# A change to a kernel

A Trainium2 kernel in raw Bass. Each change is traced through the code before it is run; then its result is given, and at the end why.

## The inputs

From the reference program:

~~~python
D_MODEL = 1024
BATCH = 1
SEQ = 256
DEPTH = 2
HEAD_DIM = 64
ATT_WIDTH = D_MODEL // 2
ATT_HEADS = ATT_WIDTH // HEAD_DIM
SG_WIDTH = D_MODEL // 4
SG_GROUPS = 4
SG_GROUP_DIM = SG_WIDTH // SG_GROUPS
CONV_WIDTH = D_MODEL // 4
MIX_WIDTH = ATT_WIDTH + SG_WIDTH + CONV_WIDTH
Q_OFF = 0
K_OFF = Q_OFF + ATT_WIDTH
V_OFF = K_OFF + ATT_WIDTH
SGU_OFF = V_OFF + ATT_WIDTH
SGV_OFF = SGU_OFF + SG_WIDTH
CA_OFF = SGV_OFF + SG_WIDTH
CG_OFF = CA_OFF + CONV_WIDTH
IN_COLS = CG_OFF + CONV_WIDTH
MOBA_BLOCK = 256
MOBA_TOPK = 3
Q_CHUNK = 128
SG_CHUNK = 128
CONV_TAPS = 31
ROPE_THETA = 10000.0
N_EXPERTS = 16
N_EXPERT_GROUPS = 4
EXPERTS_PER_GROUP = N_EXPERTS // N_EXPERT_GROUPS
TOP_K = 2
D_EXPERT = D_MODEL // 2
LN_EPS = 1e-5
NEG = -1e30
DEEPNORM_ALPHA = (2.0 * DEPTH) ** 0.25
DEEPNORM_BETA = (8.0 * DEPTH) ** -0.25
kernel_name = "hymba_moba_gmlp_conformer_grouped_moe"
_drawn_inputs = setup_inputs
def setup_inputs(seed: int = 0) -> dict:
    key = jax.random.key(seed)
    ks = jax.random.split(key, 24)
    f32 = jnp.float32
    nrm = lambda k, shape, sc: jax.random.normal(k, shape, f32) * sc
    gain = lambda k, shape: 1.0 + 0.02 * jax.random.normal(k, shape, f32)
    return {
        "x": jax.random.normal(ks[0], (BATCH, SEQ, D_MODEL), f32),
        "ln_in_g": gain(ks[1], (D_MODEL,)),
        "ln_in_b": nrm(ks[2], (D_MODEL,), 0.02),
        "w_in": nrm(ks[3], (DEPTH, D_MODEL, IN_COLS), D_MODEL ** -0.5),
        "w_out": nrm(ks[4], (DEPTH, MIX_WIDTH, D_MODEL), MIX_WIDTH ** -0.5 * DEEPNORM_BETA),
        "sg_ln_g": gain(ks[5], (DEPTH, SG_WIDTH)),
        "sg_ln_b": nrm(ks[6], (DEPTH, SG_WIDTH), 0.02),
        "sg_w": nrm(ks[7], (DEPTH, SG_GROUPS, SG_CHUNK, SG_CHUNK), SG_CHUNK ** -0.5),
        "sg_b": gain(ks[8], (DEPTH, SG_GROUPS, SG_CHUNK)),
        "conv_w": nrm(ks[9], (DEPTH, CONV_TAPS, CONV_WIDTH), CONV_TAPS ** -0.5),
        "conv_b": nrm(ks[10], (DEPTH, CONV_WIDTH), 0.02),
        "conv_ln_g": gain(ks[11], (DEPTH, CONV_WIDTH)),
        "conv_ln_b": nrm(ks[12], (DEPTH, CONV_WIDTH), 0.02),
        "ln_mix_g": gain(ks[13], (DEPTH, D_MODEL)),
        "ln_mix_b": nrm(ks[14], (DEPTH, D_MODEL), 0.02),
        "w_router": nrm(ks[15], (D_MODEL, N_EXPERTS), D_MODEL ** -0.5),
        "router_bias": nrm(ks[16], (N_EXPERTS,), 0.01),
        "w_gate": nrm(ks[17], (DEPTH, N_EXPERTS, D_MODEL, D_EXPERT), D_MODEL ** -0.5),
        "w_up": nrm(ks[18], (DEPTH, N_EXPERTS, D_MODEL, D_EXPERT), D_MODEL ** -0.5),
        "w_down": nrm(ks[19], (DEPTH, N_EXPERTS, D_EXPERT, D_MODEL), D_EXPERT ** -0.5 * DEEPNORM_BETA),
        "ln_ffn_g": gain(ks[20], (DEPTH, D_MODEL)),
        "ln_ffn_b": nrm(ks[21], (DEPTH, D_MODEL), 0.02),
    }
def setup_inputs(seed=0):
    import zlib
    import numpy as np
    out = dict(_drawn_inputs(seed))
    spreads = {}
    factors = {'sg_ln_g': 14.596,
     'sg_ln_b': 17.202,
     'sg_b': 4.627,
     'conv_b': 3.012,
     'conv_ln_g': 4.413,
     'conv_ln_b': 8.0}
    for name, (base, spread) in spreads.items():
        noise = np.random.default_rng([zlib.crc32(name.encode()), seed]).standard_normal(out[name].shape)
        drawn = base * np.exp(spread * noise) if base else spread * noise
        out[name] = __import__('jax').numpy.asarray(drawn.astype(out[name].dtype))
    for name, factor in factors.items():
        out[name] = (out[name] * factor).astype(out[name].dtype)
    return out
~~~

## The kernel

This version passes the check below. Parts that the changes do not touch are left out, as marked.

~~~python
import math
from contextlib import ExitStack
import numpy as np
import concourse.bass as bass
from concourse import mybir
ALU = mybir.AluOpType
ACT = mybir.ActivationFunctionType
AX_X = mybir.AxisListType.X
F32 = mybir.dt.float32
BF16 = mybir.dt.bfloat16
I32 = mybir.dt.int32
F32R = mybir.dt.float32r
P = 128
SEQ = 256
TB = SEQ // P
D = 1024
KC = D // P
DEPTH = 2
HD = 64
HEADS = 8
ATT = HEADS * HD
SG = 256
GROUPS = 4
CV = 256
CB = CV // P
TAPS = 31
PAD = TAPS - 1
# ... lines 28 to 32 left out
PAIRS = EXPERTS // 2
SLOTS = 64
ROUNDS = SEQ // SLOTS
# ... lines 36 to 39 left out
BANK = 512
STRIP = 32
UNIT = 4096
RING = 8
SLABS = 5 + 2
PAIR_UNITS = 6
LAYER_UNITS = SLABS + PAIR_UNITS * PAIRS
SLAB_COLS = [2048, 0, 512, 1536, 1024]
GROUP = 4
TURNS = GROUP * PAIR_UNITS // RING
ITERS = PAIRS // GROUP
assert GROUP * PAIR_UNITS % RING == 0
KEEP_START, KEEP_MIX, KEEP_ROUTER, KEEP_SLOTS = 18, 6, 18, 6
TR_ACT, TR_DVE = 2 * TB, 2 * TB
T_COS, T_SIN, T_IOTA, T_TIE, T_ID, T_FOLD, T_BEFORE, T_MASK = 0, 64, 128, 192, 208, 336, 352, 480
# ... lines 55 to 60 stand in the diff
    t = np.zeros((P, T_COLS), np.float32)
    half = HD // 2
    inv = (10000.0 ** (-np.arange(half, dtype=np.float64) / half)).astype(np.float32)
    ang = np.arange(SEQ, dtype=np.float32)[:, None] * inv[None, :]
    for b in range(TB):
        t[:, T_COS + b * half:T_COS + (b + 1) * half] = np.cos(ang[b * P:(b + 1) * P].astype(np.float64))
        t[:, T_SIN + b * half:T_SIN + (b + 1) * half] = np.sin(ang[b * P:(b + 1) * P].astype(np.float64))
# ... lines 68 to 75 left out
def trunk(nc, x, ln_in_g, ln_in_b, w_in, w_out, sg_ln_g, sg_ln_b, sg_w, sg_b, conv_w, conv_b,
          conv_ln_g, conv_ln_b, ln_mix_g, ln_mix_b, w_router, router_bias, w_gate, w_up, w_down,
          ln_ffn_g, ln_ffn_b, table, out):
    with ExitStack() as ctx:
        def sb(name, shape, dt=F32):
            return ctx.enter_context(nc.sbuf_tensor(name, [P] + shape, dt))
        def sem(name):
# ... lines 83 to 88 stand in the diff
        mix_at = nc.sbuf_base - 4 * TB * D
        normal = mix
        xT_area = sb("xT_area", [KC * SEQ])
        xT = xT_area[:, :].rearrange("p (c t) -> p c t", c=KC)
        xT_at = nc.sbuf_base - 4 * KC * SEQ
        area_a = sb("area_a", [3072])
        area_a_at = nc.sbuf_base - 4 * 3072
        area_b = sb("area_b", [3072])
        area_b_at = nc.sbuf_base - 4 * 3072
        uv = sb("uv", [TB, 2 * SG])
        uv_at = nc.sbuf_base - 4 * TB * 2 * SG
        piece_area = sb("piece_area", [2 * TB * D - TB * 2 * SG])
        v_rows = mix[:, :, 0:ATT]
        glu = sb("glu", [CB, PAD + SEQ])
        conv = mix[:, 0, 0:CB * SEQ].rearrange("p (c t) -> p c t", c=CB)
        ln_par = sb("ln_par", [2, D])
# ... lines 105 to 107 left out
        sgwT = sb("sgwT", [DEPTH, GROUPS, P])
        sgbT = sb("sgbT", [DEPTH * GROUPS])
        tapsT = sb("tapsT", [CB, DEPTH * TAPS + DEPTH])
# ... lines 111 to 140 left out
        conv_sig = area_a[:, 2048:2560].rearrange("p (c t) -> p c t", c=CB)
        by_cos = [area_b[:, i * 1024:i * 1024 + 512] for i in range(2)]
        by_sin = [area_b[:, i * 1024 + 512:i * 1024 + 1024] for i in range(2)]
        qkT = area_b[:, 0:2048].rearrange("p (i c t) -> p i c t", i=2, c=HEADS // 2)
# ... lines 145 to 150 left out
        sgw_rows = area_a[:, 0:1024].rearrange("p (n s) -> p n s", n=DEPTH * GROUPS)
        taps_rows = area_a[0:DEPTH * TAPS + DEPTH, 1024:1280]
        sgb_rows = area_a[0:DEPTH * GROUPS, 1280:1408]
# ... lines 154 to 156 left out
            area_b[:, 2304 + 32 * i:2336 + 32 * i].rearrange("p (b e) -> p b e", b=TB) for i in range(5))
        x_hi = nc.alloc_sbuf_tensor_at("x_hi", [P, KC, SEQ], F32R, offset=xT_at)
        x_lo = nc.alloc_sbuf_tensor_at("x_lo", [P, KC, SEQ], F32R, offset=area_b_at)
# ... lines 160 to 165 stand in the diff
        n_hi = nc.alloc_sbuf_tensor_at("n_hi", [P, TB, D], F32R, offset=uv_at)
        n_lo = nc.alloc_sbuf_tensor_at("n_lo", [P, TB, D], F32R, offset=uv_at + 4 * TB * D)
        y_hi = nc.alloc_sbuf_tensor_at("y_hi", [P, D], F32R, offset=mix_at)
        y_lo = nc.alloc_sbuf_tensor_at("y_lo", [P, D], F32R, offset=mix_at + 4 * D)
# ... lines 170 to 175 left out
        setup_in = sem("setup_in")
        small_in = sem("small_in")
        par_in = sem("par_in")
        col_par_in = sem("col_par_in")
        out_done = sem("out_done")
        landed = [sem(f"landed{i}") for i in range(RING)]
        first_half_in = sem("first_half_in")
        used = sem("used")
        casts = sem("casts")
        pool_const = sem("pool_const")
        sgw_masked = sem("sgw_masked")
        setup_pe = sem("setup_pe")
        setup_copied = sem("setup_copied")
        norm_ready = sem("norm_ready")
# ... lines 190 to 194 left out
        tr_act = sem("tr_act")
        tr_dve = sem("tr_dve")
        sig_ready = sem("sig_ready")
        gain_step = sem("gain_step")
        gelu_ready = sem("gelu_ready")
# ... lines 200 to 204 left out
        conv_ln_done = sem("conv_ln_done")
        conv_out = sem("conv_out")
        sg_out = sem("sg_out")
        rot_products = sem("rot_products")
        rot_done = sem("rot_done")
        v0_pe = sem("v0_pe")
# ... lines 211 to 217 stand in the diff
        probT_pe = sem("probT_pe")
        prob_ready = sem("prob_ready")
# ... lines 220 to 225 stand in the diff
        w_lo_ready = sem("w_lo_ready")
        chunk_used = sem("chunk_used")
        w_rt_scaled = sem("w_rt_scaled")
# ... lines 229 to 241 left out
        class Pass:
            def __init__(self, name, used_sem, landed_sems, unit0, used0, pair0, rounds):
# ... lines 244 to 249 left out
                self.used = used_sem
                self.landed = landed_sems
# ... lines 252 to 257 left out
        for l in range(DEPTH):
            m = Pass("main", used, landed, l * LAYER_UNITS + SLABS, l * LAYER_UNITS + SLABS, l * PAIRS, 1)
            m.s = main_sems
            more_used = sem(f"more{l}_used")
            more_landed = [sem(f"more{l}_landed{i}") for i in range(RING)]
            o = Pass("more", more_used, more_landed, l * LAYER_UNITS + SLABS, RING, 0, ROUNDS - 1)
            o.s = moe_sems(f"more{l}")
            passes.append((m, o))
        def unit_at(n):
            return ring[:, n % RING, :]
        def wait_unit(pe, n):
            pe.wait_ge(landed[n % RING], 16 * (n // RING + 1))
        def bcast_row(ap1d, n):
            return ap1d.rearrange("(a n) -> a n", a=1).to_broadcast([P, n])
        block = ctx.enter_context(nc.Block())
        @block.sync
        def _(sp):
            for b in range(TB):
                sp.dma_start(h[:, b, :], x[0, b * P:(b + 1) * P, :]).then_inc(x_in[b], 16)
            sp.dma_start(tab[:, :], table[:, 0:T_BEFORE]).then_inc(table_in, 16)
            for i, (src_in, src_mix, src_ffn) in enumerate(((ln_in_g, ln_mix_g, ln_ffn_g), (ln_in_b, ln_mix_b, ln_ffn_b))):
                sp.dma_start(col_par[:, 0, i, :], src_in.rearrange("(p c) -> p c", c=KC)).then_inc(col_par_in, 16)
                sp.dma_start(col_par[:, 1::2, i, :], src_mix.rearrange("l (p c) -> p l c", c=KC)).then_inc(col_par_in, 16)
# ... lines 281 to 288 stand in the diff
                sp.dma_start(sgw_rows, sg_w.rearrange("l g t s -> t (l g) s")).then_inc(setup_in, 16)
            def load_small():
                sp.dma_start(orders, table[:, T_BEFORE:T_COLS]).then_inc(small_in, 16)
                sp.wait_ge(pool_const, 4)
                sp.dma_start(w_rt[:, :, 0:EXPERTS], w_router.rearrange("(p c) n -> p c n", c=KC)).then_inc(small_in, 16)
                sp.dma_start(r_bias[:, :], bcast_row(router_bias, EXPERTS)).then_inc(small_in, 16)
                for dst, g, s in ((sg_ln, sg_ln_g, sg_ln_b), (cv_ln, conv_ln_g, conv_ln_b)):
                    for i, src in enumerate((g, s)):
                        sp.dma_start(dst[:, :, i, :],
                                     src.rearrange("(a l) n -> a l n", a=1).to_broadcast([P, DEPTH, SG]))\
                          .then_inc(small_in, 16)
            def load_slab(l, i, n):
                if n >= RING:
                    sp.wait_ge(used, n - RING + 1)
                dst = unit_at(n).rearrange("p (c n) -> p c n", c=KC)
                if i < 5:
                    src = w_in[l].rearrange("(p c) n -> p c n", c=KC)[:, :, SLAB_COLS[i]:SLAB_COLS[i] + BANK]
                else:
# ... lines 307 to 312 stand in the diff
            def load_pairs(l, ps, pairs, rnd, it):
                for j in range(pairs):
                    first = it * (2 * GROUP) + 2 * j
                    for u in range(PAIR_UNITS):
                        k = PAIR_UNITS * j + u
                        turn = rnd * (ITERS * GROUP * PAIR_UNITS) + it * (GROUP * PAIR_UNITS)
                        sp.wait_ge(ps.used, turn + (ps.used0 + k - RING + 1))
                        half = u // 2 if u < 4 else u - 4
# ... lines 321 to 324 left out
                        src = w[:, bass.ds(first, 2), half * 2048:(half + 1) * 2048]
                        at = (ps.unit0 + k) % RING
                        sp.dma_start(ring[:, at, :].rearrange("p (e n) -> p e n", e=2), src)\
                          .then_inc(ps.landed[at], 16)
            def load_ffn_rows(l):
                sp.wait_ge(h_ready, 2 * TB * (l + 1))
                sp.dma_start(ln_par[:, 0, :], bcast_row(ln_ffn_g[l], D)).then_inc(par_in, 16)
                sp.dma_start(ln_par[:, 1, :], bcast_row(ln_ffn_b[l], D)).then_inc(par_in, 16)
            for l in range(DEPTH):
                main, more = passes[l]
                for i in range(SLABS):
                    load_slab(l, i, l * LAYER_UNITS + i)
# ... lines 337 to 345 left out
                sp.wait_ge(routed, l + 1)
                n = sp.value_load(fullest[0:1, l:l + 1], min_val=0, max_val=SEQ)
                with sp.If(n > SLOTS):
                    sp.wait_ge(used, (l + 1) * LAYER_UNITS)
                    sp.sem_inc(more.used, RING)
# ... lines 351 to 353 left out
                    sp.wait_ge(more.used, RING + (ROUNDS - 1) * PAIRS * PAIR_UNITS)
            for b in range(TB):
                sp.wait_ge(result_ready, b + 1)
                sp.dma_start(out[0, b * P:(b + 1) * P, :], h[:, b, :]).then_inc(out_done, 16)
            sp.wait_ge(out_done, 16 * TB)
        @block.tensor
        def _(pe):
            def setup():
                pe.wait_ge(setup_in, 16 * 4)
                pe.wait_ge(sgw_masked, 1)
                nt = DEPTH * TAPS + DEPTH
# ... lines 365 to 367 left out
                pe.transpose(bank[3][:, 256:256 + DEPTH * GROUPS], sgb_rows,
                             ident[0:DEPTH * GROUPS, 0:DEPTH * GROUPS]).then_inc(setup_pe, 1)
                for n in range(DEPTH * GROUPS):
                    mm = pe.transpose(bank[6 + n // 4][:, (n % 4) * P:(n % 4 + 1) * P], sgw_rows[:, n, :], ident)
                    if n % 4 == 3:
                        mm.then_inc(setup_pe, 1)
# ... lines 374 to 377 left out
            def turn(src, b):
                for half in range(2):
                    dst = bank[2 * b + half]
                    for c in range(4):
                        mm = pe.transpose(dst[:, c * P:(c + 1) * P], src[:, b, 4 * half + c::KC], ident)
# ... lines 383 to 390 left out
            def wait_xT(l, stage, b):
                pe.wait_ge(tr_act, TR_ACT * l + TB * (stage // 2) + b + 1)
                pe.wait_ge(tr_dve, TR_DVE * l + TB * (stage // 2) + b + 1)
            def block_slab(n, b, dst):
                wait_unit(pe, n)
                w = unit_at(n).rearrange("p (c n) -> p c n", c=KC)
                for c in range(KC):
                    mm = pe.matmul(dst[:, :], xT[:, c, b * P:(b + 1) * P], w[:, c, :],
                                   start=c == 0, stop=c == KC - 1)
                if b == TB - 1:
                    mm.then_inc(used, 1)
                return mm
            def product(l, i, b):
# ... lines 404 to 408 left out
                for k, (x, part) in enumerate(((x_hi, 0), (x_hi, 1), (x_lo, 0))):
                    mm = pe.matmul(bank[4 + 2 * b + n][:, :], x[:, k0, b * P:(b + 1) * P], w[:, part, :],
                                   start=k0 == 0 and k == 0, stop=k0 == KC - 1 and k == 2)
                    if k0 == KC - 1 and b == 0 and k == 0:
                        mm.then_inc(used, 1)
# ... lines 414 to 419 stand in the diff
            def experts(l, ps, pairs, rnd, it):
                s = ps.s
                pairs_before = rnd * PAIRS + it * GROUP
# ... lines 423 to 427 left out
                def landed_unit(k):
                    at = (ps.unit0 + k) % RING
                    turns = rnd * (ITERS * TURNS * 16) + it * (TURNS * 16)
                    pe.wait_ge(ps.landed[at], turns + 16 * ((ps.load0 + k) // RING + 1))
                    return ring[:, at, :]
# ... lines 433 to 451 left out
                def gate_up(j):
                    g, at = j // GROUP, (j % GROUP) * P
                    for u in range(4):
# ... lines 455 to 465 left out
                        mm.then_inc(ps.used, 1)
# ... lines 467 to 471 left out
                def down(j):
                    nth("hidT", j)
                    for u in range(2):
# ... lines 475 to 485 left out
                        mm.then_inc(ps.used, 1)
# ... lines 487 to 503 left out
                for j in range(pairs):
                    if ps.main and j == pairs - 1:
                        pe.wait_ge(routed, l + 1)
                        fullest_here = pe.value_load(fullest[0:1, l:l + 1], min_val=0, max_val=SEQ)
# ... lines 508 to 524 left out
            for l in range(DEPTH):
                u0 = l * LAYER_UNITS
                for b in range(TB):
                    pe.wait_ge(norm_ready, 2 * TB * l + b + 1)
                    turn(normal, b)
                wait_xT(l, 0, TB - 1)
                w = unit_at(u0).rearrange("p (c n) -> p c n", c=KC)
                for k in (2, 3, 0, 1):
                    if l == 0 and k == 2:
                        pe.wait_ge(first_half_in, 16)
                    elif k == (2, 0)[l == 0]:
                        wait_unit(pe, u0)
                    for c in range(KC):
                        mm = pe.matmul(bank[4 + k // 2][:, (k % 2) * SEQ:(k % 2 + 1) * SEQ],
                                       w[:, c, k * P:(k + 1) * P], xT[:, c, :], start=c == 0, stop=c == KC - 1)
# ... lines 540 to 556 stand in the diff
                        for hp in range(HEADS // 2):
# ... lines 558 to 568 stand in the diff
                              skip_group_check=True)
                for hp in range(HEADS // 2):
                    for par in range(2):
                        q = slice(par * HD, (par + 1) * HD)
                        mm = pe.matmul(bank[6 + par][:, hp * P:(hp + 1) * P], qkT[q, 0, hp, 0:P], qkT[q, 1, hp, 0:P],
# ... lines 574 to 581 stand in the diff
                              skip_group_check=True)
                for hp in range(HEADS // 2):
                    for par in range(2):
                        q = slice(par * HD, (par + 1) * HD)
                        mm = pe.matmul(bank[2 * (hp // 2) + par][:, (hp % 2) * SEQ:(hp % 2 + 1) * SEQ],
                                       qkT[q, 0, hp, P:2 * P], qkT[q, 1, hp, :],
# ... lines 588 to 593 stand in the diff
                    for g in range(GROUPS):
                        mm = pe.matmul(bank[4][:, b * SG + g * HD:b * SG + (g + 1) * HD], sgwT[:, l, g, :],
                                       uv[:, b, SG + g * HD:SG + (g + 1) * HD], start=True, stop=True)
                mm.then_inc(spatial_pe, 1)
                block_slab(u0 + 4, 1, bank[5])
# ... lines 599 to 606 left out
                pe.wait_ge(v_ready, TB * (l + 1))
# ... lines 608 to 614 left out
                for hd in range(HEADS):
                    hp, e = hd // 2, hd % 2
                    mm = pe.matmul(bank[0][e * HD:(e + 1) * HD, hp * P:(hp + 1) * P], v_rows[:, 0, hd * HD:(hd + 1) * HD],
# ... lines 618 to 640 left out
                for b in range(TB):
                    pe.wait_ge(norm_ready, 2 * TB * l + TB + b + 1)
# ... lines 643 to 677 left out
        def _(act):
            def next_params(gain, shift, free_after):
                act.wait_ge(h_ready, free_after)
                act.dma_start(ln_par[:, 0, :], bcast_row(gain, D)).then_inc(par_in, 16)
                act.dma_start(ln_par[:, 1, :], bcast_row(shift, D)).then_inc(par_in, 16)
            def scaled_columns(stage, norm, parts):
                for b, half in parts:
                    act.wait_ge(tr_pe, 4 * stage + 2 * b + half + 1)
                    for i in range(4):
                        c = 4 * half + i
                        ins = act.activation(xT[:, c, b * P:(b + 1) * P], bank[2 * b + half][:, i * P:(i + 1) * P],
# ... lines 689 to 694 stand in the diff
                    act.wait_ge(landed[n % RING], 16 * (n // RING + 1))
                if i >= SPLITS:
                    act.wait_ge(chunk_used, 2 * KC * l + i - SPLITS + 1)
                c = OUT_CHUNKS[i % KC]
                act.activation(w_split[i % SPLITS][:, 0, :], unit_at(n)[:, c * BANK:(c + 1) * BANK], ACT.Copy)\
                   .then_inc(w_hi_ready, 1)
            def half_turned(l, b):
                act.wait_ge(tr_pe, 4 * (3 * l + 2) + 2 * b + 1)
                act.activation(xT[:, 0:4, b * P:(b + 1) * P], bank[2 * b][:, :].rearrange("p (c t) -> p c t", c=4),
                               ACT.Copy).then_inc(tr_act, 1)
# ... lines 705 to 708 left out
            def x_high(l):
                for half in range(2):
                    for b in range(TB):
                        act.wait_ge(tr_pe, 4 * (3 * l + 1) + TB * half + b + 1)
                        act.activation(x_hi[:, 4 * half:4 * half + 4, b * P:(b + 1) * P],
                                       bank[(5 + 2 * b, b)[half]][:, :].rearrange("p (c t) -> p c t", c=4), ACT.Copy)\
                           .then_inc(x_hi_ready, 1)
            def normal_high(l, b):
                act.wait_ge(norm_ready, 2 * TB * l + TB + b + 1)
                act.activation(n_hi[:, b, :], normal[:, b, :], ACT.Copy).then_inc(n_hi_ready, 1)
            def experts(l, ps, pairs, rnd, it):
# ... lines 720 to 731 left out
                for j in range(pairs):
                    if j % GROUP == 0:
                        tokens(j // GROUP)
                    act.wait_ge(ps.used, units_before + (ps.used0 + PAIR_UNITS * j + 3))
                    act.activation(silu, bank[2][:, :], ACT.Silu).then_inc(s["silu"], 1)
                    nth("pick_t", j)
                    act.activation(unread, bank[j % 2][:, 0:SEQ], ACT.Copy, accum_out=slot_gate[:, j % 2:j % 2 + 1])\
# ... lines 739 to 742 left out
                    for n in range(2):
                        if n == 0:
                            nth("down_half", j)
                        else:
                            act.wait_ge(ps.used, units_before + (ps.used0 + PAIR_UNITS * (j + 1)))
                        act.activation(y_hi[:, n * BANK:(n + 1) * BANK], bank[5 + n][:, :], ACT.Copy,
                                       scale=slot_gate[:, j % 2:j % 2 + 1]).then_inc(s["y_hi"], 1)
            act.preload_act_table(ACT.Identity)
# ... lines 751 to 771 stand in the diff
                        if qb == 0:
                            src, dst = bank[6 + hd % 2][:, (hd // 2) * P:(hd // 2 + 1) * P], prob0[:, hd, :]
                        else:
                            src = bank[2 * (hd // 4) + hd % 2][:, (hd // 2 % 2) * SEQ:(hd // 2 % 2 + 1) * SEQ]
# ... lines 776 to 778 left out
                act.wait_ge(used, l * LAYER_UNITS + 5)
                act.activation(v_rows[:, 1, :], bank[5][:, :], ACT.Copy).then_inc(v_ready, 1)
                for g in (1, 3, 5):
                    act.wait_ge(probT_pe, 6 * l + g + 1)
                    act.activation(probT[:, g, :], bank[(g + 6) % 8][:, :], ACT.Copy).then_inc(probT_act, 1)
# ... lines 784 to 792 left out
                if l == 0:
                    act.wait_ge(shift_pe, 1)
                    act.activation(shift_logits[:, :], bank[5][:, 0:DEPTH], ACT.Copy).then_inc(shift_copied, 1)
# ... lines 796 to 806 left out
                n = act.value_load(fullest[0:1, l:l + 1], min_val=0, max_val=SEQ)
# ... lines 808 to 812 left out
        def _(pool):
# ... lines 814 to 821 left out
            pool.memset(half_neg[:, :], -0.5).then_inc(pool_const, 1)
            pool.memset(ones_bf[:, :], 1.0).then_inc(pool_const, 1)
            pool.memset(glu[:, :, 0:PAD], 0.0).then_inc(pool_const, 1)
# ... lines 825 to 833 stand in the diff
                pool.wait_ge(par_in, 32 * (first // TB + 1))
                pool.tensor_tensor(h[:, b, :], normal[:, b, :], ln_par[:, 0, :], ALU.mult).then_inc(gain_step, 1)
# ... lines 836 to 841 stand in the diff
                    a = by_cos[b].rearrange("p (h x d) -> p h x d", h=HEADS, x=2)
                    s = by_sin[b].rearrange("p (h x d) -> p h x d", h=HEADS, x=2)
                    o = qk_rows[:, b, i * ATT:(i + 1) * ATT].rearrange("p (h x d) -> p h x d", h=HEADS, x=2)
# ... lines 845 to 854 stand in the diff
                        pool.tensor_tensor(w_rt_gain[:, n, :, :], w_rt[:, :, :],
                                           col_par[:, 2 * n + 1, 0, :].unsqueeze(2).to_broadcast([P, KC, STRIP]),
                                           ALU.mult).then_inc(w_rt_scaled, 1)
# ... lines 858 to 863 left out
                for b in range(TB):
                    gain_and_shift(b, 2 * TB * l + TB)
# ... lines 866 to 870 left out
        def _(dve):
            steps = [0]
            def step(ins):
                steps[0] += 1
                ins.then_inc(dve_step, 1)
                dve.wait_ge(dve_step, steps[0])
            norms = [0]
            def norm_stats(src, b, width):
                parts = max(1, width // BANK)
                w = width // parts
                for k in range(parts):
                    ins = dve.bn_stats(stats[:, b, k, :], src[:, k * w:(k + 1) * w])
                step(ins)
# ... lines 884 to 890 left out
            def norm_apply(i, src, dst, b, gain, shift, signal):
                step(dve.scalar_tensor_tensor(out=dst, in0=src, scalar=mv[:, b, 0:1], in1=gain,
                                              op0=ALU.subtract, op1=ALU.mult))
# ... lines 894 to 896 left out
            def norm_center(i, src, b):
                dve.wait_ge(ln_rstd, i + 1)
                dve.tensor_scalar(normal[:, b, :], src, mv[:, b, 0:1], rstd[:, i:i + 1], ALU.subtract, ALU.mult)\
                   .then_inc(norm_ready, 1)
# ... lines 901 to 904 left out
            def half_turned(l, b):
                dve.wait_ge(tr_pe, 4 * (3 * l + 2) + 2 * b + 2)
                dve.tensor_copy(xT[:, 4:8, b * P:(b + 1) * P], bank[2 * b + 1][:, :].rearrange("p (c t) -> p c t", c=4))\
                   .then_inc(tr_dve, 1)
            def scaled_columns(stage, norm):
                for b in range(TB):
                    dve.wait_ge(tr_pe, 4 * stage + 2 * b + 2)
                    for c in range(4):
                        ins = dve.tensor_scalar(xT[:, 4 + c, b * P:(b + 1) * P], bank[2 * b + 1][:, c * P:(c + 1) * P],
# ... lines 914 to 919 stand in the diff
                dve.tensor_tensor(w[:, 1, :], unit_at(l * LAYER_UNITS + 5 + i // KC)[:, c * BANK:(c + 1) * BANK],
                                  w[:, 0, :].bitcast(F32), ALU.subtract).then_inc(w_lo_ready, 1)
            def x_low(l):
                for half in range(2):
                    dve.wait_ge(tr_pe, 4 * (3 * l + 1) + 3 + half)
                    for b in range(TB):
                        dve.wait_ge(x_hi_ready, 2 * TB * l + TB * half + b + 1)
                        dve.tensor_tensor(x_lo[:, 4 * half:4 * half + 4, b * P:(b + 1) * P],
                                          bank[(5 + 2 * b, b)[half]][:, :].rearrange("p (c t) -> p c t", c=4),
                                          x_hi[:, 4 * half:4 * half + 4, b * P:(b + 1) * P].bitcast(F32), ALU.subtract)\
# ... lines 930 to 936 left out
            def residual(l, b, n):
                half = h[:, b, n * BANK:(n + 1) * BANK]
                step(dve.scalar_tensor_tensor(out=half, in0=half, scalar=ALPHA, in1=bank[4 + 2 * b + n][:, :],
                                              op0=ALU.mult, op1=ALU.add))
                return dve.bn_stats(stats[:, b, n, :], half)
            def rotary_products(l, i):
                for b in range(TB):
# ... lines 944 to 946 left out
                    for t0, dst in ((T_COS, by_cos[b]), (T_SIN, by_sin[b])):
                        angle = tab[:, t0 + b * 32:t0 + (b + 1) * 32].unsqueeze(1).to_broadcast([P, 16, 32])
                        ins = dve.tensor_tensor(dst.rearrange("p (h d) -> p h d", d=HD // 2), src, angle, ALU.mult)
                    ins.then_inc(rot_products, 1)
# ... lines 951 to 996 left out
            def experts(l, ps, pairs, rnd, it):
# ... lines 998 to 1012 left out
                def weighted_picks(j):
                    g, at = j // GROUP, (j % GROUP) * P
# ... lines 1015 to 1025 left out
                def sum_stats(j, parts):
                    for k in parts:
                        n, b = k // 2, k % 2
                        nth("added", j, k + 1, 4)
                        dve.bn_stats(stats[:, b, n, :], acc[:, b, n * BANK:(n + 1) * BANK]).then_inc(s["stats"], 1)
# ... lines 1031 to 1033 left out
                for j in range(pairs):
                    nth("silu", j)
                    dve.wait_ge(ps.used, units_before + (ps.used0 + PAIR_UNITS * j + 4))
# ... lines 1037 to 1046 left out
                    dve.tensor_scalar(back[:, :, :], bank[j % 2][:, 0:SEQ].rearrange("p (b t) -> p b t", b=TB), 0.0, None,
# ... lines 1048 to 1052 left out
                    for n in range(2):
                        nth("y_hi", j, n + 1, 2)
                        half = slice(n * BANK, (n + 1) * BANK)
                        dve.scalar_tensor_tensor(out=y_lo[:, half], in0=bank[5 + n][:, :],
                                                 scalar=slot_gate[:, j % 2:j % 2 + 1], in1=y_hi[:, half].bitcast(F32),
                                                 op0=ALU.mult, op1=ALU.subtract).then_inc(s["y_lo"], 1)
# ... lines 1059 to 1064 left out
            for b in range(TB):
                dve.wait_ge(x_in[b], 16)
                x_norm.append(norm_stats(h[:, b, :], b, D))
            for b in range(TB):
                norm_center(x_norm[b], h[:, b, :], b)
# ... lines 1070 to 1090 stand in the diff
                        tap = tapsT[:, cb, l * TAPS + k:l * TAPS + k + 1]
                        src = glu[:, cb, k:k + SEQ]
                        if k == 0:
                            ins = dve.tensor_scalar(conv[:, cb, :], src, tap,
                                                    tapsT[:, cb, DEPTH * TAPS + l:DEPTH * TAPS + l + 1], ALU.mult, ALU.add)
                        else:
                            dve.wait_ge(conv_step, CB * TAPS * l + n - 1)
# ... lines 1098 to 1103 stand in the diff
                    dve.tensor_copy(ident_bf[:, :], ident).then_inc(casts, 1)
                    dve.tensor_copy(mask_bf[:, :], orders[:, P:3 * P]).then_inc(casts, 1)
                    dve.wait_ge(casts, 3)
                dve.wait_ge(used, l * LAYER_UNITS + 2)
                rotary_products(l, 0)
                dve.wait_ge(used, l * LAYER_UNITS + 3)
                rotary_products(l, 1)
# ... lines 1111 to 1120 stand in the diff
                for qb in range(TB):
                    for i in range((2, 4)[qb]):
                        dve.wait_ge(scores_pe, 6 * l + 2 * qb + i + 1)
                        if qb == 0:
# ... lines 1125 to 1129 left out
                        ins = dve.tensor_reduce(dst, src, AX_X, ALU.max)
                    step(ins)
# ... lines 1132 to 1134 left out
                for b in range(TB):
                    for g in range(GROUPS):
                        ins = dve.scalar_tensor_tensor(
                            out=mix[:, b, ATT + g * HD:ATT + (g + 1) * HD],
                            in0=bank[4][:, b * SG + g * HD:b * SG + (g + 1) * HD],
                            scalar=sgbT[:, l * GROUPS + g:l * GROUPS + g + 1],
                            in1=uv[:, b, g * HD:(g + 1) * HD], op0=ALU.add, op1=ALU.mult)
                ins.then_inc(sg_out, 1)
# ... lines 1143 to 1181 left out
                else:
                    dve.wait_ge(par_in, 32 * (2 * l + 3))
# ... lines 1184 to 1204 left out
~~~

## The check

Each version is built for the chip and then run in the instruction-level simulator with its race detector on. The run must end, and the outputs must be finite and agree with the reference within bounds. A version can fail by a data race, a semaphore race, a deadlock, NaN or inf, wrong values, a read of memory that it has not written, or a refusal by the build. The simulator fills memory that was never written with NaN and refuses most reads of bytes that still belong to an earlier tile. The race detector takes semaphore waits and drains, with what follows from them, as order. Queue order serves between TensorE's matmuls and transposes, except in the row-tile case below; on another engine it does not order a compute instruction's write after an earlier compute instruction's read, whatever the distance. It also counts as data races, when nothing orders them, two engines on one PSUM bank and 32-partition quadrant, reads included; two matmuls from different row tiles of one tiling mode into one bank and quadrant; and two Pool instructions in which different Q7 cores both read or both write the same 16 partitions, the cores being counted from each operand's start partition. A wait on an engine's compute instruction covers its earlier compute instructions. Most reads of SBUF or PSUM bytes last written under another tensor's name are refused, padding included.

## Change 1, to the kernel above

~~~diff
--- before.py
+++ after.py
@@ -55,6 +55,8 @@
 T_COLS = T_MASK + 256
 OUT_CHUNKS = [4, 5, 6, 7, 0, 1, 2, 3]
 SPLITS = 4
+IN_SPLITS = 7
+IN_CHUNKS = 2 * KC
 LN_TILES = 4 * TB
 COL_NORMS = 2 * DEPTH
 def constants():
@@ -83,6 +85,7 @@
             return ctx.enter_context(nc.semaphore(name))
         bank = [ctx.enter_context(nc.psum_tensor(f"bank{i}", [P, BANK], F32)) for i in range(8)]
         ring = sb("ring", [RING, UNIT])
+        ring_at = nc.sbuf_base - 4 * RING * UNIT
         h = sb("h", [TB, D])
         acc = h
         mix = sb("mix", [TB, D])
@@ -160,6 +163,12 @@
         w_split = [nc.alloc_sbuf_tensor_at(f"w_split{i}", [P, 2, BANK], F32R,
                                            offset=area_a_at + i * 4096 if i < 3 else area_b_at + 8192)
                    for i in range(SPLITS)]
+        xi_hi = nc.alloc_sbuf_tensor_at("xi_hi", [P, KC, SEQ], F32R, offset=uv_at)
+        xi_lo = nc.alloc_sbuf_tensor_at("xi_lo", [P, KC, SEQ], F32R, offset=area_b_at + 4096)
+        in_hi_at = [uv_at + 8192 + 2048 * i for i in range(4)] + [area_b_at + 2048, area_a_at + 6144, area_a_at + 10240]
+        in_hi = [nc.alloc_sbuf_tensor_at(f"in_hi{i}", [P, BANK], F32R, offset=at) for i, at in enumerate(in_hi_at)]
+        in_slots = sorted({(l * LAYER_UNITS + 1 + n) % RING for l in range(DEPTH) for n in range(2)})
+        in_lo = {at: nc.alloc_sbuf_tensor_at(f"in_lo{at}", [P, UNIT], F32R, offset=ring_at + 4 * UNIT * at) for at in in_slots}
         xe = nc.alloc_sbuf_tensor_at("xe", [P, KC, GROUP * P], F32, offset=xT_at)
         pick = nc.alloc_sbuf_tensor_at("pick", [P, TB, GROUP * P], F32R, offset=area_a_at + 8192)
         back = nc.alloc_sbuf_tensor_at("back", [P, TB, P], F32R, offset=area_b_at + 1024)
@@ -211,7 +220,6 @@
         v_ready = sem("v_ready")
         qkT_pe = sem("qkT_pe")
         qkT_act = sem("qkT_act")
-        qkT_dve = sem("qkT_dve")
         scores_pe = sem("scores_pe")
         max_ready = sem("max_ready")
         exp_done = sem("exp_done")
@@ -220,6 +228,12 @@
         probT_act = sem("probT_act")
         probT_dve = sem("probT_dve")
         proj_pe = sem("proj_pe")
+        xi_hi_ready = sem("xi_hi_ready")
+        xi_lo_ready = sem("xi_lo_ready")
+        in_hi_ready = sem("in_hi_ready")
+        in_lo_ready = sem("in_lo_ready")
+        in_chunk_used = sem("in_chunk_used")
+        taps_copied = sem("taps_copied")
         x_hi_ready = sem("x_hi_ready")
         x_lo_ready = sem("x_lo_ready")
         w_hi_ready = sem("w_hi_ready")
@@ -281,8 +295,6 @@
                 sp.dma_start(col_par[:, 2::2, i, :], src_ffn[0:DEPTH - 1].rearrange("l (p c) -> p l c", c=KC))\
                   .then_inc(col_par_in, 16)
             def load_setup():
-                sp.dma_start(ln_par[:, 0, :], bcast_row(ln_in_g, D)).then_inc(par_in, 16)
-                sp.dma_start(ln_par[:, 1, :], bcast_row(ln_in_b, D)).then_inc(par_in, 16)
                 sp.dma_start(taps_rows[0:DEPTH * TAPS, :], conv_w.rearrange("l k c -> (l k) c")).then_inc(setup_in, 16)
                 sp.dma_start(taps_rows[DEPTH * TAPS:, :], conv_b).then_inc(setup_in, 16)
                 sp.dma_start(sgb_rows, sg_b.rearrange("l g t -> (l g) t")).then_inc(setup_in, 16)
@@ -307,6 +319,8 @@
                     src = w_out[l].rearrange("(c p) n -> p c n", p=P)[:, :, (i - 5) * BANK:(i - 4) * BANK]
                 if n == 0:
                     sp.dma_start(dst[:, :, CV:], src[:, :, CV:]).then_inc(first_half_in, 16)
+                    sp.dma_start(ln_par[:, 0, :], bcast_row(ln_in_g, D)).then_inc(par_in, 16)
+                    sp.dma_start(ln_par[:, 1, :], bcast_row(ln_in_b, D)).then_inc(par_in, 16)
                     sp.dma_start(dst[:, :, 0:CV], src[:, :, 0:CV]).then_inc(landed[0], 16)
                 else:
                     sp.dma_start(dst, src).then_inc(landed[n % RING], 16)
@@ -414,6 +428,21 @@
                 if b == TB - 1:
                     mm.then_inc(chunk_used, 1)
                 return mm
+            def in_product(l, i, b):
+                n, c = i // KC, i % KC
+                if i == 0:
+                    pe.wait_ge(xi_hi_ready, TB * l + b + 1)
+                    pe.wait_ge(xi_lo_ready, TB * l + b + 1)
+                if b == 0:
+                    pe.wait_ge(in_lo_ready, IN_CHUNKS * l + i + 1)
+                w_hi, w_lo = in_hi[i % IN_SPLITS][:, :], in_lo[(l * LAYER_UNITS + 1 + n) % RING][:, c * BANK:(c + 1) * BANK]
+                for k, (x, w) in enumerate(((xi_hi, w_hi), (xi_hi, w_lo), (xi_lo, w_hi))):
+                    mm = pe.matmul(bank[2 * n + b][:, :], x[:, c, b * P:(b + 1) * P], w,
+                                   start=c == 0 and k == 0, stop=c == KC - 1 and k == 2)
+                    if b == TB - 1 and c == KC - 1 and k == 1:
+                        mm.then_inc(used, 1)
+                if b == TB - 1:
+                    mm.then_inc(in_chunk_used, 1)
             def rows_slab(n, banks):
                 for b in range(TB):
                     block_slab(n, b, bank[banks[b]])
@@ -540,17 +569,19 @@
                 mm.then_inc(used, 1)
                 if l == 0:
                     setup()
-                rows_slab(u0 + 1, (0, 1))
-                if l == 0:
-                    pe.wait_ge(setup_copied, 1)
-                rows_slab(u0 + 2, (2, 3))
+                for i in range(IN_CHUNKS):
+                    if l == 0 and i == KC:
+                        pe.wait_ge(setup_copied, 1)
+                    for b in range(TB):
+                        in_product(l, i, b)
+                rows_slab(u0 + 3, (6, 7))
                 pe.wait_ge(conv_step, CB * TAPS * (l + 1))
                 for b in range(TB):
                     for cb in range(CB):
                         mm = pe.transpose(bank[4][:, b * CV + cb * P:b * CV + (cb + 1) * P],
                                           conv[:, cb, b * P:(b + 1) * P], ident)
                 mm.then_inc(convT_pe, 1)
-                rows_slab(u0 + 3, (6, 7))
+                block_slab(u0 + 4, 0, bank[5]).then_inc(v0_pe, 1)
                 pe.wait_ge(rot_done, 2 * TB * (l + 1))
                 for b in range(TB):
                     for i in range(2):
@@ -558,11 +589,8 @@
                             mm = pe.transpose(bank[2 * i + b][:, hp * P:(hp + 1) * P],
                                               qk_rows[:, b, i * ATT + hp * P:i * ATT + (hp + 1) * P], ident)
                         mm.then_inc(qkT_pe, 1)
-                pe.wait_ge(conv_ln_done, TB * (l + 1))
-                block_slab(u0 + 4, 0, bank[4]).then_inc(v0_pe, 1)
                 pe.wait_ge(gelu_ready, TB * (l + 1))
-                pe.wait_ge(qkT_act, 2 * l + 1)
-                pe.wait_ge(qkT_dve, 2 * l + 1)
+                pe.wait_ge(qkT_act, 4 * l + 2)
                 for par in range(2):
                     pe.matmul(bank[6 + par][:, :], ident_bf[:, :],
                               mask_bf[:, P:2 * P].unsqueeze(1).to_broadcast([P, 4, P]), start=True, stop=False,
@@ -574,8 +602,7 @@
                                        start=False, stop=True, skip_group_check=True)
                         if hp == HEADS // 2 - 1:
                             mm.then_inc(scores_pe, 1)
-                pe.wait_ge(qkT_act, 2 * (l + 1))
-                pe.wait_ge(qkT_dve, 2 * (l + 1))
+                pe.wait_ge(qkT_act, 4 * (l + 1))
                 for i in range(4):
                     pe.matmul(bank[i][:, :], ident_bf[:, :],
                               mask_bf[:, :].unsqueeze(1).to_broadcast([P, 2, 2 * P]), start=True, stop=False,
@@ -588,6 +615,7 @@
                                        start=False, stop=True, skip_group_check=True)
                         if hp % 2 == 1:
                             mm.then_inc(scores_pe, 1)
+                pe.wait_ge(conv_ln_done, TB * (l + 1))
                 pe.wait_ge(v_ready, TB * l + 1)
                 for b in range(TB):
                     pe.wait_ge(sgv_ready, TB * l + b + 1)
@@ -689,6 +717,20 @@
                                              ACT.Identity, scale=col_par[:, norm, 0, c:c + 1],
                                              bias=col_par[:, norm, 1, c:c + 1])
                     ins.then_inc(tr_act, 1)
+            def in_x_high(l):
+                for b in range(TB):
+                    act.wait_ge(tr_dve, TR_DVE * l + b + 1)
+                    act.wait_ge(tr_act, TR_ACT * l + b + 1)
+                    act.activation(xi_hi[:, :, b * P:(b + 1) * P], xT[:, :, b * P:(b + 1) * P], ACT.Copy)\
+                       .then_inc(xi_hi_ready, 1)
+            def in_w_high(l, i):
+                n = l * LAYER_UNITS + 1 + i // KC
+                if i % KC == 0:
+                    act.wait_ge(landed[n % RING], 16 * (n // RING + 1))
+                if i >= IN_SPLITS:
+                    act.wait_ge(in_chunk_used, IN_CHUNKS * l + i - IN_SPLITS + 1)
+                act.activation(in_hi[i % IN_SPLITS][:, :], unit_at(n)[:, i % KC * BANK:(i % KC + 1) * BANK], ACT.Copy)\
+                   .then_inc(in_hi_ready, 1)
             def w_high(l, i):
                 n = l * LAYER_UNITS + 5 + i // KC
                 if i % KC == 0:
@@ -751,21 +793,38 @@
             act.wait_ge(col_par_in, 16 * 6)
             for l in range(DEPTH):
                 scaled_columns(3 * l, 2 * l, [(0, 0), (1, 0)])
+                in_x_high(l)
+                for i in range(IN_SPLITS):
+                    in_w_high(l, i)
                 act.wait_ge(used, l * LAYER_UNITS + 1)
                 act.activation(conv_sig, bank[5][:, :].rearrange("p (c t) -> p c t", c=CB), ACT.Sigmoid)\
                    .then_inc(sig_ready, 1)
+                if l == 0:
+                    act.wait_ge(setup_pe, DEPTH + 1)
+                    nt = DEPTH * TAPS + DEPTH
+                    act.activation(tapsT[:, :, :], bank[3][:, 0:CB * nt].rearrange("p (c k) -> p c k", c=CB), ACT.Copy)\
+                       .then_inc(taps_copied, 1)
+                    act.activation(sgbT[:, :], bank[3][:, 256:256 + DEPTH * GROUPS], ACT.Copy)
+                    for n in range(DEPTH):
+                        ins = act.activation(sgwT[:, n, :, :], bank[6 + n][:, :].rearrange("p (g t) -> p g t", g=GROUPS),
+                                             ACT.Copy)
+                    ins.then_inc(setup_copied, 1)
+                for i in range(IN_SPLITS, IN_CHUNKS):
+                    in_w_high(l, i)
                 next_params(ln_mix_g[l], ln_mix_b[l], 2 * TB * l + TB)
+                act.wait_ge(used, l * LAYER_UNITS + 4)
+                for b in range(TB):
+                    act.activation(uv[:, b, :], bank[6 + b][:, :], ACT.Gelu_apprx_tanh).then_inc(gelu_ready, 1)
+                act.wait_ge(v0_pe, l + 1)
+                act.activation(v_rows[:, 0, :], bank[5][:, :], ACT.Copy).then_inc(v_ready, 1)
+                for b in range(TB):
+                    for i in range(2):
+                        act.wait_ge(qkT_pe, 4 * l + 2 * b + i + 1)
+                        act.activation(qkT[:, i, :, b * P:(b + 1) * P],
+                                       bank[2 * i + b][:, :].rearrange("p (c t) -> p c t", c=4), ACT.Copy)\
+                           .then_inc(qkT_act, 1)
                 act.wait_ge(conv_ln_done, TB * (l + 1))
                 act.activation(mix[:, :, ATT + SG:D], mix[:, :, ATT + SG:D], ACT.Silu).then_inc(conv_out, 1)
-                act.wait_ge(used, l * LAYER_UNITS + 4)
-                for b in range(TB):
-                    act.activation(uv[:, b, :], bank[6 + b][:, :], ACT.Gelu_apprx_tanh).then_inc(gelu_ready, 1)
-                for b in range(TB):
-                    act.wait_ge(qkT_pe, 4 * l + 2 * b + 1)
-                    act.activation(qkT[:, 0, :, b * P:(b + 1) * P],
-                                   bank[b][:, :].rearrange("p (c t) -> p c t", c=4), ACT.Copy).then_inc(qkT_act, 1)
-                act.wait_ge(v0_pe, l + 1)
-                act.activation(v_rows[:, 0, :], bank[4][:, :], ACT.Copy).then_inc(v_ready, 1)
                 for qb in range(TB):
                     act.wait_ge(max_ready, TB * l + qb + 1)
                     for hd in range(HEADS):
@@ -825,9 +884,6 @@
             pool.memset(w_rt[:, :, EXPERTS:STRIP], 0.0).then_inc(pool_const, 1)
             pool.wait_ge(pool_const, 4)
             inverse_deviations(TB)
-            pool.wait_ge(setup_in, 16 * 4)
-            pool.affine_select(out=sgw_rows, in_=sgw_rows, compare_op=ALU.is_ge, fill=0.0, base=0,
-                               pattern=[[0, DEPTH * GROUPS], [-1, P]], channel_multiplier=1).then_inc(sgw_masked, 1)
             products = [0]
             def gain_and_shift(b, first):
                 pool.wait_ge(norm_ready, first + b + 1)
@@ -836,6 +892,12 @@
                 products[0] += 1
                 pool.wait_ge(gain_step, products[0])
                 pool.tensor_tensor(h[:, b, :], h[:, b, :], ln_par[:, 1, :], ALU.add).then_inc(h_ready, 1)
+            pool.wait_ge(norm_ready, TB)
+            for b in range(TB):
+                gain_and_shift(b, 0)
+            pool.wait_ge(setup_in, 16 * 4)
+            pool.affine_select(out=sgw_rows, in_=sgw_rows, compare_op=ALU.is_ge, fill=0.0, base=0,
+                               pattern=[[0, DEPTH * GROUPS], [-1, P]], channel_multiplier=1).then_inc(sgw_masked, 1)
             def rotate(l, i):
                 for b in range(TB):
                     pool.wait_ge(rot_products, 2 * TB * l + 2 * i + b + 1)
@@ -845,10 +907,11 @@
                     pool.tensor_tensor(o[:, :, 0, :], a[:, :, 0, :], s[:, :, 1, :], ALU.subtract)
                     pool.tensor_tensor(o[:, :, 1, :], a[:, :, 1, :], s[:, :, 0, :], ALU.add).then_inc(rot_done, 1)
             for l in range(DEPTH):
-                pool.wait_ge(norm_ready, 2 * TB * l + TB)
-                for b in range(TB):
-                    gain_and_shift(b, 2 * TB * l)
-                if l == 0:
+                if l:
+                    pool.wait_ge(norm_ready, 2 * TB * l + TB)
+                    for b in range(TB):
+                        gain_and_shift(b, 2 * TB * l)
+                else:
                     pool.wait_ge(small_in, 16 * 7)
                     pool.wait_ge(col_par_in, 16 * 6)
                     for n in range(DEPTH):
@@ -914,6 +977,19 @@
                                                 col_par[:, norm, 0, 4 + c:5 + c], col_par[:, norm, 1, 4 + c:5 + c],
                                                 ALU.mult, ALU.add)
                     ins.then_inc(tr_dve, 1)
+            def in_x_low(l):
+                for b in range(TB):
+                    dve.wait_ge(xi_hi_ready, TB * l + b + 1)
+                    for half in range(2):
+                        x = slice(4 * half, 4 * half + 4), slice(b * P, (b + 1) * P)
+                        ins = dve.tensor_tensor(xi_lo[:, x[0], x[1]], xT[:, x[0], x[1]],
+                                                xi_hi[:, x[0], x[1]].bitcast(F32), ALU.subtract)
+                    ins.then_inc(xi_lo_ready, 1)
+            def in_w_low(l, i):
+                dve.wait_ge(in_hi_ready, IN_CHUNKS * l + i + 1)
+                at, cols = (l * LAYER_UNITS + 1 + i // KC) % RING, slice(i % KC * BANK, (i % KC + 1) * BANK)
+                dve.tensor_tensor(in_lo[at][:, cols], ring[:, at, cols], in_hi[i % IN_SPLITS][:, :].bitcast(F32),
+                                  ALU.subtract).then_inc(in_lo_ready, 1)
             def w_low(l, i):
                 dve.wait_ge(w_hi_ready, 2 * KC * l + i + 1)
                 w, c = w_split[i % SPLITS], OUT_CHUNKS[i % KC]
@@ -1070,21 +1146,18 @@
             dve.wait_ge(col_par_in, 16 * 6)
             for l in range(DEPTH):
                 scaled_columns(3 * l, 2 * l)
+                in_x_low(l)
+                for i in range(IN_SPLITS):
+                    in_w_low(l, i)
                 if l == 0:
-                    dve.wait_ge(setup_pe, DEPTH + 1)
-                    nt = DEPTH * TAPS + DEPTH
-                    dve.tensor_copy(tapsT[:, :, :], bank[3][:, 0:CB * nt].rearrange("p (c k) -> p c k", c=CB))
-                    dve.tensor_copy(sgbT[:, :], bank[3][:, 256:256 + DEPTH * GROUPS])
-                    for n in range(DEPTH):
-                        ins = dve.tensor_copy(sgwT[:, n, :, :], bank[6 + n][:, :].rearrange("p (g t) -> p g t", g=GROUPS))
-                    ins.then_inc(setup_copied, 1)
-                    dve.wait_ge(setup_copied, 1)
                     dve.wait_ge(pool_const, 4)
                 dve.wait_ge(sig_ready, l + 1)
                 dve.tensor_tensor(glu[:, :, PAD:PAD + SEQ], bank[4][:, :].rearrange("p (c t) -> p c t", c=CB),
                                   conv_sig, ALU.mult).then_inc(glu_ready, 1)
                 dve.wait_ge(glu_ready, l + 1)
                 dve.wait_ge(h_ready, 2 * TB * l + TB)
+                if l == 0:
+                    dve.wait_ge(taps_copied, 1)
                 for k in range(TAPS):
                     for cb in range(CB):
                         n = CB * k + cb
@@ -1098,6 +1171,8 @@
                             ins = dve.scalar_tensor_tensor(out=conv[:, cb, :], in0=src, scalar=tap,
                                                            in1=conv[:, cb, :], op0=ALU.mult, op1=ALU.add)
                         ins.then_inc(conv_step, 1)
+                    if k % 2 == 1 and IN_SPLITS + k // 2 < IN_CHUNKS:
+                        in_w_low(l, IN_SPLITS + k // 2)
                 if l == 0:
                     dve.wait_ge(small_in, 16 * 7)
                     dve.tensor_copy(before_bf[:, :], orders[:, 0:P]).then_inc(casts, 1)
@@ -1111,10 +1186,6 @@
                 dve.wait_ge(convT_pe, l + 1)
                 layer_norms(lambda b: bank[4][:, b * CV:(b + 1) * CV], lambda b: mix[:, b, ATT + SG:D],
                             cv_ln[:, l, 0, :], cv_ln[:, l, 1, :], CV, conv_ln_done)
-                for b in range(TB):
-                    dve.wait_ge(qkT_pe, 4 * l + 2 * b + 2)
-                    dve.tensor_copy(qkT[:, 1, :, b * P:(b + 1) * P],
-                                    bank[2 + b][:, :].rearrange("p (c t) -> p c t", c=4)).then_inc(qkT_dve, 1)
                 dve.wait_ge(gelu_ready, TB * (l + 1))
                 layer_norms(lambda b: uv[:, b, SG:2 * SG], lambda b: uv[:, b, SG:2 * SG],
                             sg_ln[:, l, 0, :], sg_ln[:, l, 1, :], SG, sgv_ready)
~~~

### Trace

1. The hunks in order.
- Constants: `IN_SPLITS = 7`, `IN_CHUNKS = 16`.
- `ring_at` is recorded.
- New aliases: `xi_hi`, `xi_lo`, seven `in_hi`, and `in_lo` over ring slots.
- Semaphores: `qkT_dve` removed; `xi_*`, `in_*` and `taps_copied` added.
- Sync: the first `ln_par` loads move behind the first half of slab 0.
- PE: `in_product` replaces `rows_slab` for slabs 1 and 2 (banks 0 to 3). Slab 3 moves before the conv transposes, and the v0 slab goes to bank 5. Waits change to `qkT_act` 4l+2 and 4l+4, and `conv_ln_done` moves later.
- ACT: `in_x_high` and `in_w_high` added; it takes the setup copies, all qkT copies and v0 from bank 5.
- Pool: the first gain and shift moves before the `affine_select`.
- DVE: `in_x_low` and `in_w_low` added, nine of the latter between conv taps; setup and qkT copies removed.

2. Addresses, in bytes.
- `xi_hi` is uv 0..8192 and `in_hi[0..3]` are uv 8192..16384. uv (4096) plus `piece_area` (12288) is 16384, so they fit.
- `xi_lo` is area_b 4096..12288, and `in_hi[4]` is area_b 2048..4096.
- `in_hi[5]` is area_a 6144..8192 and `in_hi[6]` is area_a 10240..12288. `conv_sig` is area_a 8192..10240 and the setup rows end at 5632, so area_a has no clash during setup.
- In area_b, `by_cos[0]` is 0..2048, `by_sin[0]` 2048..4096, `by_cos[1]` 4096..6144, `by_sin[1]` 6144..8192. The rotary products therefore share bytes with `in_hi[4]` and `xi_lo`. Step 6 takes this up.

3. Can the start of layer 0 hang?
- Pool waits `norm_ready` 2 and `par_in` 32. Sync issues those loads in `load_slab` with n == 0, with no wait in front there. Then Pool raises `h_ready` and masks.
- PE `setup()` waits `sgw_masked`. ACT waits `setup_pe` 3 and raises `taps_copied` and `setup_copied`. ACT's earlier `in_w_high(0..6)` waits only for slab 1's landing.
- PE chunk 0 needs `in_lo_ready` 1, which DVE gives before its `sig_ready` wait. The chain advances.

4. The chunk recycling by hand, l = 0.
- ACT i = 7 waits `in_chunk_used` 1 and rewrites `in_hi[0]`, which chunk 0 read. i = 8 waits 2, and i = 15 waits 9, meaning chunks 0..8 are complete.
- DVE emits `in_w_low(7)` at k = 1, `in_w_low(8)` at k = 3 and `in_w_low(15)` at k = 17, nine in all. DVE's read of `in_hi[0]` at i = 0 precedes `in_lo_ready` 1, which PE waited for before chunk 0.
- `in_lo` overwrites the ring chunk in place after `in_hi_ready`, hence after ACT's read. PE reads it under the name `in_lo`, which DVE wrote. LAYER_UNITS is 7 + 48 = 55, so the layer slots are 1, 2 and 0, 1, all present in `in_slots`.

5. Is the `used` increment a completion of the bank?
- `if b == TB - 1 and c == KC - 1 and k == 1: mm.then_inc(used, 1)` fires before the k = 2 matmul (`xi_lo`, `w_hi`), which still accumulates into bank[2n+1].
- DVE reads slab 1's banks after `dve.wait_ge(used, l * LAYER_UNITS + 2)`. For bank 1 the missing matmul is in chunk 7. DVE has already passed `in_hi_ready` 16, for which ACT waited `in_chunk_used` 9. Chunk 8 is later than chunk 7, so bank 1 is ordered.
- For slab 2, DVE waits `used` +3 and then `rotary_products(l, 1)` reads banks 2 and 3. The last write of bank 3 is chunk 15, b = 1, k = 2, issued after the counted matmul. ACT's chain reaches only count 9, and nothing in the printed DVE code waits for `in_chunk_used` 16. A PE write and a DVE read of one bank and its quadrants are therefore unordered. The Trainium skill's PSUM page names exactly that pair as a collision.

6. May `rotary_products(l, 0)` write area_b when it does?
- It is gated by `used` +2, the end of slab 1. DVE's best knowledge of PE is chunk 8, from step 5.
- It writes `by_sin[0]` over `in_hi[4]`, and `by_cos[1]` and `by_sin[1]` over the first half of `xi_lo`.
- PE chunk 11 reads `in_hi[11 % 7]` = `in_hi[4]`. A chunk c reads `xi_lo[:, c, ...]` at area_b 4096 + 1024·c, so columns c = 0..3 occupy 4096..8192. Chunks 8..11 are i % 8 = 0..3.
- Chunk 8 is covered. Chunks 9, 10 and 11 read `xi_lo` c = 1, 2, 3 at 5120..8192, and no wait orders those reads before the DVE writes.
- The conv taps k = 18..30 lie between, which gives time but no order.
- Other DVE waits: `small_in` comes from sync loads, whose placement is left out, and only in layer 0. `casts` and `conv_step` are DVE's own, and `h_ready` is Pool's first half. In layer 1 none reaches PE chunks 9..11.
- Lines 944 to 946 inside `rotary_products` are left out. They are unchanged, so they cannot name `in_chunk_used`.

7. Remaining places.
- v0 into bank 5: ACT's sigmoid read of it precedes `sig_ready`, `glu_ready` and `conv_step`, which PE waited for.
- `v_rows[:, 0]` overwrites `conv` bytes after `v0_pe`, which covers the transposes queued before it.
- Gelu writes uv over `xi_hi` after `used` +4. Slab 3's matmuls follow slab 2's, so the reads are covered.
- qkT: ACT's order is (b0,i0), (b0,i1), (b1,i0), (b1,i1), so 4l+2 gives both operands for the first 128 tokens, and 4l+4 all of them.
- Bank 4 is rewritten by the spatial matmuls only after `conv_ln_done`. Banks 2, 3, 6 and 7 wait for `setup_copied` before chunk 8. `sgbT` reaches DVE through PE's wait and `spatial_pe`.

8. Weighing. No hang, illegal operand or unwritten read was found. Two orders are missing. The earlier is DVE's rotary write over `xi_lo` and `in_hi[4]` while PE chunks 9 to 11 have not been shown complete. The second is bank 3, read after an increment attached one matmul too early. A detector that counts only waits should report one of them in any schedule. The forecast is a data race, with residual doubt for the unseen lines.

Verdict before the run: it fails with a data race (chance of passing: 9 in 100).

### Result

The version failed with a data race.

~~~text
RaceCondition: Single-core race (core 0)
WRITE(area_b) without proper synchronization with prior op READ(in_hi4_61) which is PE instruction #149, but this WRITE is only synchronized with PE instructions through #131.
Prior Instruction I-856 :  PE Matmult out=[dt.float32@bank3_set:[[512, 128], [1, 512]]] in=[dt.float32r@in_hi4_61_set:[[512, 128], [1, 512]], dt.float32r@xi_lo_56_set+896:[[2048, 128], [1, 128]]] start_tensor_calc=False stop_tensor_calc=False tile_size=(128, 128) tile_position=(0, 0)  update:S[in_chunk_used]++1
Current Instruction I-5358 : DVE TensorTensor out=[dt.float32@area_b_set+512:[[3072, 128], [1, 512]]] in=[dt.float32@bank0_set:[[512, 128], [1, 512]], dt.float32@tab_set+64:[[352, 128], [0, 16], [1, 32]]] op=AluOpType.mult  update:S[rot_products]++1
Prior Instruction Traceback:
  File 
~~~

## Trying a fix

Step 6 found this: the write at `area_b` +512 is `by_sin[0]`, and the PE read of `in_hi4` with `xi_lo` +896 is chunk 11, b = 1. DVE needs chunk count 12 there, and count 16 for the bank 3 fault of step 5.

~~~diff
--- before.py
+++ after.py
@@ -1180,7 +1180,7 @@
                     dve.tensor_copy(mask_bf[:, :], orders[:, P:3 * P]).then_inc(casts, 1)
                     dve.wait_ge(casts, 3)
-                dve.wait_ge(used, l * LAYER_UNITS + 2)
+                dve.wait_ge(in_chunk_used, IN_CHUNKS * l + 12)
                 rotary_products(l, 0)
-                dve.wait_ge(used, l * LAYER_UNITS + 3)
+                dve.wait_ge(in_chunk_used, IN_CHUNKS * (l + 1))
                 rotary_products(l, 1)
                 dve.wait_ge(convT_pe, l + 1)
~~~

Count 16l+12 covers every read of `in_hi[4]` and of `xi_lo` columns 0 to 3; 16l+16 covers the last write of bank 3. DVE has issued all sixteen `in_w_low` by then and ACT's last chunk needs only count 9, so neither wait closes a cycle. The remaining risk is an alias in left-out lines or an order that the first message hid. Chance of passing: 77 in 100.

The patched version passed the check.

The run confirms that both counts are reachable and that no order is missing to the detector; it was a simulator run, not a chip. The patch cures the fault and gives up only the overlap of the first rotary products with chunks 9 to 11 and that of the second ones with the last matmul of chunk 15. The second wait was not tested alone, and its bank 3 reading rests on left-out lines. "ACT's last chunk needs only count 9" holds for layer 0; the count is 16l + 9, 25 in layer 1. `used` still fires at k = 1, so a later reader of bank 1 or bank 3 must not rely on that increment alone.

## Why change 1 failed

The rule is the check's: waits and drains count as order, so a DVE write must come, by these, after the last PE read of every alias on its bytes. Of PE's matmuls, a count of `used` covers only the one that raises it and the ones before it. The gap in the message, 149 − 131 = 18 matmuls, is three chunks of six, which agrees with a bound at the end of chunk 8.

Before the change `rows_slab` ran slabs 1 and 2 on `xT` and the ring, so PE read nothing in area_b there, and `block_slab` raised `used` on its last matmul, which closed the bank as well.

The Trainium skill's architecture page calls unsynchronised access by two engines to the same memory a real hazard. Whether a chip would be hit depends on timing, since conv taps 18 to 30 run in between; not run.

The trace in hindsight. Step 6 decided it: it named the chunk, both shared buffers and the bound at chunk 8. The runs settle the doubt about an unseen order over area_b.

Step 5's bank 3 fault was not reported by itself. It rests on the left-out source lines of `rotary_products`; the message prints only bank0, for the first call. The patched version closes it in any case, because the second call waits for the chunk count raised at the final k = 2 matmul. Step 7's path for `sgbT` through `spatial_pe` rests on a DVE wait that is left out; the printed DVE wait on `convT_pe` gives the same order, since PE raises it after its wait on `setup_copied`.

To carry over. When new operands are laid over a scratch area, compare each later writer's wait with the last read of every alias in those bytes: here `used` + 2 marked the end of slab 1's reads of the ring, while slab 2 could still be reading `in_hi[4]` and `xi_lo`. Take a bank's completion from a signal on its last matmul or on a later one.
